# Rescheduling across Activation, Vector and Tensor engines in the second block: norm hand-over with filler matmuls, value copies, head-square sums, first logarithm pieces

A Trainium2 kernel in raw Bass, reviewed for correctness before it was run.

## The reference

~~~python
import jax, jax.numpy as jnp
from jax import lax
import numpy as np
D_MODEL = 1024
BATCH = 1
SEQ = 512
DEPTH = 2
N_HEADS = 16
N_KV_HEADS = 2
HEAD_DIM = 64
GROUP = N_HEADS // N_KV_HEADS
ROT_DIM = HEAD_DIM // 4
ROPE_THETA = 500000.0
WINDOW = 128
BLOCK = 128
CONV_CH = D_MODEL // 2
CONV_WIDTH = 31
D_FF = -(-(8 * D_MODEL) // (3 * 256)) * 256
EPS = 1e-6
Q_W = N_HEADS * HEAD_DIM
KV_W = N_KV_HEADS * HEAD_DIM
IN_W = Q_W + 2 * KV_W + 2 * CONV_CH + 2 * D_MODEL
SPLITS = tuple(int(s) for s in np.cumsum([Q_W, KV_W, KV_W, CONV_CH, CONV_CH, D_MODEL])[:])
def rmsnorm(x, g):
    xf = x.astype(jnp.float32)
    y = xf * lax.rsqrt(jnp.mean(xf * xf, axis=-1, keepdims=True) + EPS)
    return (y * g.astype(jnp.float32)).astype(x.dtype)
def layernorm(x, g, b):
    xf = x.astype(jnp.float32)
    mu = jnp.mean(xf, axis=-1, keepdims=True)
    var = jnp.mean(jnp.square(xf - mu), axis=-1, keepdims=True)
    y = (xf - mu) * lax.rsqrt(var + EPS)
    return (y * g.astype(jnp.float32) + b.astype(jnp.float32)).astype(x.dtype)
def rope_tables(seq):
    inv_freq = ROPE_THETA ** (-jnp.arange(0, ROT_DIM, 2, dtype=jnp.float32) / ROT_DIM)
    ang = jnp.arange(seq, dtype=jnp.float32)[:, None] * inv_freq[None, :]
    return jnp.cos(ang), jnp.sin(ang)
def partial_rope(x, cos, sin):
    half = ROT_DIM // 2
    c = cos[None, :, None, :].astype(x.dtype)
    s = sin[None, :, None, :].astype(x.dtype)
    x1, x2, xp = x[..., :half], x[..., half:ROT_DIM], x[..., ROT_DIM:]
    return jnp.concatenate([x1 * c - x2 * s, x2 * c + x1 * s, xp], axis=-1)
def sliding_window_attention(q, k, v, sinks):
    B, T = q.shape[0], q.shape[1]
    nb = T // BLOCK
    qb = q.reshape(B, nb, BLOCK, N_KV_HEADS, GROUP, HEAD_DIM)
    def band(t):
        tp = jnp.pad(t, ((0, 0), (BLOCK, 0), (0, 0), (0, 0)))
        tp = tp.reshape(B, nb + 1, BLOCK, N_KV_HEADS, HEAD_DIM)
        return jnp.concatenate([tp[:, :-1], tp[:, 1:]], axis=2)
    kb, vb = band(k), band(v)
    scale = HEAD_DIM ** -0.5
    s = jnp.einsum('bnqkgd,bnskd->bnkgqs', qb, kb,
                   preferred_element_type=jnp.float32) * scale
    qi = jnp.arange(BLOCK)[:, None]
    sj = jnp.arange(2 * BLOCK)[None, :]
    rel = qi + BLOCK - sj
    kpos = jnp.arange(nb)[:, None, None] * BLOCK - BLOCK + sj
    mask = (rel >= 0) & (rel < WINDOW) & (kpos >= 0)
    s = jnp.where(mask[None, :, None, None], s, -jnp.inf)
    sink = sinks.astype(jnp.float32).reshape(N_KV_HEADS, GROUP)[None, None, :, :, None, None]
    m = jnp.maximum(jnp.max(s, axis=-1, keepdims=True), sink)
    p = jnp.exp(s - m)
    p = p / (jnp.sum(p, axis=-1, keepdims=True) + jnp.exp(sink - m))
    o = jnp.einsum('bnkgqs,bnskd->bnqkgd', p.astype(v.dtype), vb)
    return o.reshape(B, T, N_HEADS * HEAD_DIM)
def conformer_conv(u, ug, w_dw, b_dw, ln_g, ln_b, w_pw):
    a = u * jax.nn.sigmoid(ug)
    y = lax.conv_general_dilated(
        a, w_dw[:, None, :].astype(a.dtype), window_strides=(1,),
        padding=[(CONV_WIDTH - 1, 0)],
        dimension_numbers=('NWC', 'WIO', 'NWC'),
        feature_group_count=CONV_CH) + b_dw.astype(a.dtype)
    y = layernorm(y, ln_g, ln_b)
    y = jax.nn.silu(y)
    return jnp.einsum('btc,cd->btd', y, w_pw)
def first_inputs(seed: int = 0) -> dict:
    key = jax.random.key(seed)
    ks = jax.random.split(key, 16)
    f32 = jnp.float32
    def nrm(k, shape, scale):
        return jax.random.normal(k, shape, f32) * scale
    return {
        "x": nrm(ks[0], (BATCH, SEQ, D_MODEL), 1.0),
        "norm_mix": 1.0 + nrm(ks[1], (DEPTH, D_MODEL), 0.02),
        "w_in": nrm(ks[2], (DEPTH, D_MODEL, IN_W), D_MODEL ** -0.5),
        "q_norm": 1.0 + nrm(ks[3], (DEPTH, HEAD_DIM), 0.02),
        "k_norm": 1.0 + nrm(ks[4], (DEPTH, HEAD_DIM), 0.02),
        "sinks": nrm(ks[5], (DEPTH, N_HEADS), 0.5),
        "conv_w": nrm(ks[6], (DEPTH, CONV_WIDTH, CONV_CH), CONV_WIDTH ** -0.5),
        "conv_b": nrm(ks[7], (DEPTH, CONV_CH), 0.02),
        "conv_ln_g": 1.0 + nrm(ks[8], (DEPTH, CONV_CH), 0.02),
        "conv_ln_b": nrm(ks[9], (DEPTH, CONV_CH), 0.02),
        "w_conv_out": nrm(ks[10], (DEPTH, CONV_CH, D_MODEL), CONV_CH ** -0.5),
        "w_out": nrm(ks[11], (DEPTH, D_MODEL, D_MODEL), D_MODEL ** -0.5),
        "norm_ffn": 1.0 + nrm(ks[12], (DEPTH, D_MODEL), 0.02),
        "w_gate_up": nrm(ks[13], (DEPTH, D_MODEL, 2 * D_FF), D_MODEL ** -0.5),
        "w_down": nrm(ks[14], (DEPTH, D_FF, D_MODEL), D_FF ** -0.5),
    }
def first_block(x, norm_mix, w_in, q_norm, k_norm, sinks, conv_w, conv_b, conv_ln_g,
              conv_ln_b, w_conv_out, w_out, norm_ffn, w_gate_up, w_down):
    B, T = x.shape[0], x.shape[1]
    cos, sin = rope_tables(T)
    for l in range(DEPTH):
        h = rmsnorm(x, norm_mix[l])
        proj = jnp.einsum('btd,de->bte', h, w_in[l])
        q, k, v, u, ug, ga, gb = jnp.split(proj, SPLITS, axis=-1)
        q = q.reshape(B, T, N_HEADS, HEAD_DIM)
        k = k.reshape(B, T, N_KV_HEADS, HEAD_DIM)
        v = v.reshape(B, T, N_KV_HEADS, HEAD_DIM)
        q = partial_rope(rmsnorm(q, q_norm[l]), cos, sin)
        k = partial_rope(rmsnorm(k, k_norm[l]), cos, sin)
        a_out = sliding_window_attention(q, k, v, sinks[l])
        c_out = conformer_conv(u, ug, conv_w[l], conv_b[l], conv_ln_g[l],
                               conv_ln_b[l], w_conv_out[l])
        merged = jax.nn.sigmoid(ga) * a_out + jax.nn.sigmoid(gb) * c_out
        x = x + jnp.einsum('btd,de->bte', merged, w_out[l])
        h2 = rmsnorm(x, norm_ffn[l])
        gu = jnp.einsum('btd,df->btf', h2, w_gate_up[l])
        g, up = jnp.split(gu, 2, axis=-1)
        x = x + jnp.einsum('btf,fd->btd', jax.nn.silu(g) * up, w_down[l])
    return x
DEPTH_2 = 1
EXPAND = 2
D_MIX = EXPAND * D_MODEL
D_SSD = D_MIX // 2
D_SB = D_MIX - D_SSD
N_SSD_HEADS = D_SSD // HEAD_DIM
N_SB_HEADS = D_SB // HEAD_DIM
SSD_GROUPS = 2
SSD_STATE = 128
CONV_WIDTH_2 = 4
D_CONV = D_SSD + 2 * SSD_GROUPS * SSD_STATE
SSD_CHUNK = 128
SB_BLOCK = 128
D_FF_2 = -(-8 * D_MODEL // (3 * 256)) * 256
N_MOD = 6
IN_SPLITS = [int(s) for s in np.cumsum([D_SSD, D_CONV, N_SSD_HEADS, D_SB, D_SB])]
D_IN_PROJ = IN_SPLITS[-1] + D_SB
def rms_norm(x, w):
    xf = x.astype(jnp.float32)
    y = xf * lax.rsqrt(jnp.mean(xf * xf, axis=-1, keepdims=True) + EPS)
    return (y * w.astype(jnp.float32)).astype(x.dtype)
def causal_depthwise_conv(u, w, b):
    out = lax.conv_general_dilated(
        u, w[:, None, :], window_strides=(1,), padding=[(CONV_WIDTH_2 - 1, 0)],
        dimension_numbers=("NWC", "WIO", "NWC"), feature_group_count=u.shape[-1])
    return out + b
def ssd_chunked(x, dt, a, b_mat, c_mat):
    bsz, seq, n_heads, p = x.shape
    g, n = b_mat.shape[2], b_mat.shape[3]
    e = n_heads // g
    nc, t = seq // SSD_CHUNK, SSD_CHUNK
    xg = (x * dt[..., None]).reshape(bsz, nc, t, g, e, p)
    a_dt = jnp.moveaxis((a * dt).reshape(bsz, nc, t, g, e), 2, -1)
    a_cs = jnp.cumsum(a_dt, axis=-1)
    bm = b_mat.reshape(bsz, nc, t, g, n)
    cm = c_mat.reshape(bsz, nc, t, g, n)
    idx = jnp.arange(t)
    causal = idx[:, None] >= idx[None, :]
    seg = a_cs[..., :, None] - a_cs[..., None, :]
    decay = jnp.exp(jnp.where(causal, seg, -jnp.inf))
    scores = jnp.einsum("bclgn,bcsgn->bcgls", cm, bm)
    y_diag = jnp.einsum("bcgls,bcgels,bcsgep->bclgep", scores, decay, xg)
    decay_states = jnp.exp(a_cs[..., -1:] - a_cs)
    states = jnp.einsum("bclgn,bcgel,bclgep->bcgepn", bm, decay_states, xg)
    chunk_decay = jnp.exp(a_cs[..., -1])
    def step(carry, inp):
        st, dec = inp
        return carry * dec[..., None, None] + st, carry
    init = jnp.zeros_like(states[:, 0])
    _, prev_states = lax.scan(step, init, (jnp.moveaxis(states, 1, 0), jnp.moveaxis(chunk_decay, 1, 0)))
    prev_states = jnp.moveaxis(prev_states, 0, 1)
    y_off = jnp.einsum("bclgn,bcgepn,bcgel->bclgep", cm, prev_states, jnp.exp(a_cs))
    return (y_diag + y_off).reshape(bsz, seq, n_heads, p)
def ssd_mixer(z, xbc, dt_raw, conv_w, conv_b, dt_bias, a_log, d_skip, norm_w):
    bsz, seq, _ = z.shape
    f32 = jnp.float32
    xbc = jax.nn.silu(causal_depthwise_conv(xbc, conv_w, conv_b)).astype(f32)
    xs = xbc[..., :D_SSD]
    bm = xbc[..., D_SSD:D_SSD + SSD_GROUPS * SSD_STATE].reshape(bsz, seq, SSD_GROUPS, SSD_STATE)
    cm = xbc[..., D_SSD + SSD_GROUPS * SSD_STATE:].reshape(bsz, seq, SSD_GROUPS, SSD_STATE)
    xh = xs.reshape(bsz, seq, N_SSD_HEADS, HEAD_DIM)
    dt = jax.nn.softplus(dt_raw.astype(f32) + dt_bias.astype(f32))
    a = -jnp.exp(a_log.astype(f32))
    y = ssd_chunked(xh, dt, a, bm, cm) + d_skip.astype(f32)[:, None] * xh
    y = y.reshape(bsz, seq, D_SSD) * jax.nn.silu(z.astype(f32))
    yg = y.reshape(bsz, seq, SSD_GROUPS, D_SSD // SSD_GROUPS)
    yg = yg * lax.rsqrt(jnp.mean(yg * yg, axis=-1, keepdims=True) + EPS)
    return (yg.reshape(bsz, seq, D_SSD) * norm_w.astype(f32)).astype(z.dtype)
def stick_breaking_mixer(q, k, v, q_norm_w, k_norm_w):
    bsz, seq, _ = q.shape
    f32 = jnp.float32
    q = rms_norm(q.reshape(bsz, seq, N_SB_HEADS, HEAD_DIM), q_norm_w).astype(f32).transpose(0, 2, 1, 3)
    k = rms_norm(k.reshape(bsz, seq, N_SB_HEADS, HEAD_DIM), k_norm_w).astype(f32).transpose(0, 2, 1, 3)
    vh = v.reshape(bsz, seq, N_SB_HEADS, HEAD_DIM).astype(f32).transpose(0, 2, 1, 3)
    scale = HEAD_DIM ** -0.5
    outs = []
    for blk in range(seq // SB_BLOCK):
        start, end = blk * SB_BLOCK, (blk + 1) * SB_BLOCK
        qb, kp, vp = q[:, :, start:end], k[:, :, :end], vh[:, :, :end]
        logits = jnp.einsum("bhqd,bhkd->bhqk", qb, kp) * scale
        t_pos = start + jnp.arange(SB_BLOCK)
        s_pos = jnp.arange(end)
        strict = s_pos[None, :] < t_pos[:, None]
        log_rem = jnp.where(strict, jax.nn.log_sigmoid(-logits), 0.0)
        log_between = lax.cumsum(log_rem, axis=3, reverse=True) - log_rem
        weights = jnp.where(strict, jnp.exp(jax.nn.log_sigmoid(logits) + log_between), 0.0)
        outs.append(jnp.einsum("bhqk,bhkd->bhqd", weights, vp))
    o = jnp.concatenate(outs, axis=2)
    return o.transpose(0, 2, 1, 3).reshape(bsz, seq, D_SB).astype(v.dtype)
def second_inputs(seed: int = 0) -> dict:
    key = jax.random.key(seed)
    ks = jax.random.split(key, 24)
    f32 = jnp.float32
    nrm = lambda k, shape, s: jax.random.normal(k, shape, f32) * s
    dt0 = jnp.exp(jax.random.uniform(ks[8], (DEPTH_2, N_SSD_HEADS), f32,
                                     float(np.log(1e-3)), float(np.log(1e-1))))
    dt_bias = dt0 + jnp.log(-jnp.expm1(-dt0))
    return {
        "x": nrm(ks[0], (BATCH, SEQ, D_MODEL), 1.0),
        "c": nrm(ks[1], (BATCH, D_MODEL), 1.0),
        "w_ada": nrm(ks[2], (DEPTH_2, D_MODEL, N_MOD * D_MODEL), 0.5 * D_MODEL ** -0.5),
        "b_ada": nrm(ks[3], (DEPTH_2, N_MOD * D_MODEL), 0.01),
        "norm1_w": 1.0 + nrm(ks[4], (DEPTH_2, D_MODEL), 0.02),
        "w_in": nrm(ks[5], (DEPTH_2, D_MODEL, D_IN_PROJ), D_MODEL ** -0.5),
        "conv_w": nrm(ks[6], (DEPTH_2, CONV_WIDTH_2, D_CONV), CONV_WIDTH_2 ** -0.5),
        "conv_b": nrm(ks[7], (DEPTH_2, D_CONV), 0.01),
        "dt_bias": dt_bias,
        "a_log": jnp.log(jax.random.uniform(ks[9], (DEPTH_2, N_SSD_HEADS), f32, 1.0, 16.0)),
        "d_skip": 1.0 + nrm(ks[10], (DEPTH_2, N_SSD_HEADS), 0.02),
        "ssd_norm_w": 1.0 + nrm(ks[11], (DEPTH_2, D_SSD), 0.02),
        "q_norm_w": 1.0 + nrm(ks[12], (DEPTH_2, HEAD_DIM), 0.02),
        "k_norm_w": 1.0 + nrm(ks[13], (DEPTH_2, HEAD_DIM), 0.02),
        "w_out": nrm(ks[14], (DEPTH_2, D_MIX, D_MODEL), D_MIX ** -0.5),
        "norm2_w": 1.0 + nrm(ks[15], (DEPTH_2, D_MODEL), 0.02),
        "w_gate": nrm(ks[16], (DEPTH_2, D_MODEL, D_FF_2), D_MODEL ** -0.5),
        "w_up": nrm(ks[17], (DEPTH_2, D_MODEL, D_FF_2), D_MODEL ** -0.5),
        "w_down": nrm(ks[18], (DEPTH_2, D_FF_2, D_MODEL), D_FF_2 ** -0.5),
    }
def second_block(x, c, w_ada, b_ada, norm1_w, w_in, conv_w, conv_b, dt_bias, a_log, d_skip,
              ssd_norm_w, q_norm_w, k_norm_w, w_out, norm2_w, w_gate, w_up, w_down):
    cond = jax.nn.silu(c)
    for layer in range(DEPTH_2):
        mod = (cond @ w_ada[layer] + b_ada[layer])[:, None, :]
        sh1, sc1, g1, sh2, sc2, g2 = jnp.split(mod, N_MOD, axis=-1)
        h = rms_norm(x, norm1_w[layer]) * (1.0 + sc1) + sh1
        proj = h @ w_in[layer]
        z, xbc, dt_raw, q, k, v = jnp.split(proj, IN_SPLITS, axis=-1)
        y_ssd = ssd_mixer(z, xbc, dt_raw, conv_w[layer], conv_b[layer], dt_bias[layer],
                          a_log[layer], d_skip[layer], ssd_norm_w[layer])
        y_sb = stick_breaking_mixer(q, k, v, q_norm_w[layer], k_norm_w[layer])
        mix = jnp.concatenate([y_ssd, y_sb], axis=-1) @ w_out[layer]
        x = x + g1 * mix
        h = rms_norm(x, norm2_w[layer]) * (1.0 + sc2) + sh2
        ffn = (jax.nn.silu(h @ w_gate[layer]) * (h @ w_up[layer])) @ w_down[layer]
        x = x + g2 * ffn
    return x
def setup_inputs(seed=0):
    out = dict(first_inputs(seed))
    for name, value in second_inputs(seed + 1).items():
        if name != "x":
            out[name + "_2"] = value
    return out
def reference(
    x, norm_mix, w_in, q_norm, k_norm, sinks, conv_w, conv_b, conv_ln_g, conv_ln_b, w_conv_out,
    w_out, norm_ffn, w_gate_up, w_down, c_2, w_ada_2, b_ada_2, norm1_w_2, w_in_2, conv_w_2,
    conv_b_2, dt_bias_2, a_log_2, d_skip_2, ssd_norm_w_2, q_norm_w_2, k_norm_w_2, w_out_2,
    norm2_w_2, w_gate_2, w_up_2, w_down_2,
):
    x = first_block(
        x, norm_mix, w_in, q_norm, k_norm, sinks, conv_w, conv_b, conv_ln_g, conv_ln_b,
        w_conv_out, w_out, norm_ffn, w_gate_up, w_down,
    )
    return second_block(
        x, c_2, w_ada_2, b_ada_2, norm1_w_2, w_in_2, conv_w_2, conv_b_2, dt_bias_2, a_log_2,
        d_skip_2, ssd_norm_w_2, q_norm_w_2, k_norm_w_2, w_out_2, norm2_w_2, w_gate_2, w_up_2,
        w_down_2,
    )
_drawn_inputs = setup_inputs
def setup_inputs(seed=0):
    import zlib
    import numpy as np
    out = dict(_drawn_inputs(seed))
    spreads = {}
    factors = {'norm_mix': 4.391,
     'q_norm': 8.0,
     'k_norm': 8.0,
     'sinks': 8.0,
     'conv_b': 2.93,
     'conv_ln_g': 5.027,
     'conv_ln_b': 5.571,
     'norm_ffn': 2.827,
     'b_ada_2': 5.878,
     'norm1_w_2': 8.0,
     'conv_b_2': 64.0,
     'd_skip_2': 200.0,
     'ssd_norm_w_2': 173.07,
     'q_norm_w_2': 80.627,
     'k_norm_w_2': 86.918,
     'norm2_w_2': 22.727}
    for name, (base, spread) in spreads.items():
        noise = np.random.default_rng([zlib.crc32(name.encode()), seed]).standard_normal(out[name].shape)
        drawn = base * np.exp(spread * noise) if base else spread * noise
        out[name] = __import__('jax').numpy.asarray(drawn.astype(out[name].dtype))
    for name, factor in factors.items():
        out[name] = (out[name] * factor).astype(out[name].dtype)
    return out
~~~

## The kernel before

This version passed the check below.

Parts that the change does not touch are left out, as marked.

~~~python
import concourse.bass as bass
from concourse import mybir
from contextlib import ExitStack
F32, F32R, BF16, I32 = mybir.dt.float32, mybir.dt.float32r, mybir.dt.bfloat16, mybir.dt.int32
ACT, ALU = mybir.ActivationFunctionType, mybir.AluOpType
AX = mybir.AxisListType
P, T, D = 128, 512, 1024
KT = D // P
BLK = T // P
DEPTH = 2
HD, NH = 64, 16
FT = 22
CT, TAPS = 4, 31
EPS = 1e-6
NEG = -1.0e30
RW, RR = 4, 2
C_U, C_K, C_Q, C_V, C_GATE, C_CO, C_WO, C_GU, C_DN = 0, 8, 9, 17, 18, 34, 38, 46, 90
C_LAYER = 112
B_DT, B_XBC, B_Z, B_V, B_Q, B_K, B_WO, B_GU, B_DN = 0, 1, 13, 21, 29, 37, 45, 61, 105
C_BLOCK2 = C_LAYER * DEPTH
N_CHUNKS = C_BLOCK2 + 127
def columns(spec):
# ... lines 23 to 27 left out
LAYER_PARAMS, LAYER_COLS = columns([("norm_mix", KT), ("norm_ffn", KT), ("qk_gain", 9), ("sink", NH),
                                    ("conv_w", CT * TAPS), ("conv_b", CT), ("ln_g", CT), ("ln_b", CT)])
XT = 12
MIX_PARAMS, MIX_COLS = columns([("c", KT), ("b_ada", 48), ("norm1", KT), ("norm2", KT), ("conv_w", XT * 4),
                                ("conv_b", XT), ("dt_bias", 1), ("a_log", 1), ("d_skip", KT), ("ssd_norm", KT),
                                ("q_gain", 1), ("k_gain", 1)])
N_PARAMS = LAYER_COLS * DEPTH + MIX_COLS
CONSTS, N_CONSTS = columns([("ident", P), ("ones", P), ("halves", 64), ("later", P), ("keep", P), ("swap", P),
                            ("cos", T), ("sin", T)])
def build(nc, x_t, stream, ada, params, consts, masks, out_t):
    ctx = ExitStack()
    with ctx:
        def sb(name, shape, dt=F32, on=ctx):
            return on.enter_context(nc.sbuf_tensor(name, shape, dt))
        def stage(name):
            return ctx.enter_context(nc.semaphore(name))
# ... lines 44 to 52 left out
        raw = sb("raw", [P, RR, D])
        wh, wl = sb("wh", [P, RW, D], F32R), sb("wl", [P, RW, D], F32R)
        tmp = sb("tmp", [P, 6, T])
        par, cst = sb("par", [P, N_PARAMS]), sb("cst", [P, N_CONSTS])
# ... lines 57 to 86 left out
        with ExitStack() as region:
            ah, al = sb("ah", [P, FT * T], F32R, region), sb("al", [P, FT * T], F32R, region)
        with ExitStack() as region:
            xc = sb("xc", [P, XT, T], F32, region)
# ... lines 91 to 117 left out
        bank = ctx.enter_context(nc.psum_tensor("bank", [P, 8, T], F32))
# ... lines 119 to 121 left out
        SB_AT, SB_ALL, SB_FIRST = {0: 0, 1: 512, 2: 896, 3: 1152}, 1280, 896
        SB_BANK = [{j: (3 * e + min(j, 2)) * T + (2 * P if j == 3 else 0) for j in range(BLK)} for e in range(2)]
# ... lines 124 to 139 left out
        hh_ready, hl_ready = stage("hh_ready"), stage("hl_ready")
        x_new = stage("x_new")
        lin_free = stage("lin_free")
        k_wide, k_spread, k_swapped, k_ready, q_swapped = (stage(n) for n in ("k_wide", "k_spread", "k_swapped", "k_ready", "q_swapped"))
# ... lines 144 to 195 left out
        SQ_MIX, SQ_QK, SQ_LN, SQ_FFN, SQ_LAYER = 0, 8, 17, 21, 29
        M_U, M_K, M_KSPREAD, M_KSWAP, M_V, M_VT, M_GU, M_LAYER = 0, 8, 14, 17, 26, 28, 29, 73
        M_Q = [9, 10, 12, 15, 18, 20, 22, 24]
        M_SWAP = [11, 13, 16, 19, 21, 23, 25, 27]
        EARLY_GATES, AHEAD = 2, 2
        CO_FROM = 13
        ROOTS = 5
        KSUM, QSUM = 4, 16
        CB, MB, SB, RB = C_BLOCK2, DEPTH * M_LAYER, DEPTH * SQ_LAYER, ROOTS * DEPTH
        M_DT, M_XBC, M_Z, M_SQ, M_OUT = 0, 1, 13, 21, 37
        S_NORM1, S_SSD, S_HEADS, S_NORM2 = 0, 8, 16, 32
        N1, N2 = 2 * DEPTH, 2 * DEPTH + 1
        XN = 16 * DEPTH
        SSD_EARLY, SSD_STEP = 14, 6
        TAPS_U, TAPS_Q = [2, 3, 4, 2, 4, 5], [5, 4, 3, 4, 5, 5, 5, 5]
        SPLIT = 20
        PRODUCTS = [(0, j) for j in range(SPLIT)] + [(1, j) for j in range(TAPS)]
        N_ADDS = len(PRODUCTS) - 2
        PRODUCTS_AT = {2: 3, C_K: 2, C_Q: 4, C_V: 4, C_GATE: 2, C_GATE + 1: 3, C_GATE + 2: 2}
        PRODUCTS_AT |= {i: 2 for i in range(3, C_K)} | {i: 3 for i in range(C_Q + 1, C_V)}
        ADDS_AT = {2: 1, C_K: 2, C_V: 4, C_GATE: 2, C_GATE + 1: 4, C_GATE + 2: 2}
        ADDS_AT |= {i: 2 for i in range(3, C_K)} | {i: 3 for i in range(C_Q, C_V)}
        LN_TMP = [0, 1, 4, 5]
        LN_SUM, LN_MEAN, LN_SQUARES, LN_VAR, LN_ROOT, LN_NORM, LN_TANH, LN_HI, LN_REST = 2, 4, 5, 6, 7, 8, 10, 11, 12
        PAIRS = NH // 2
        def piece(t, p, e):
            return 4 * t + 2 * p + e
        def ssd_blocks(t):
            return range(SSD_EARLY, 22) if t == 0 else range(SSD_STEP * t + 16, SSD_STEP * t + 22)
        def ssd_tile_after(t, i):
            n = ssd_blocks(t)[i] + 1
            return n // KT - 1 if n % KT == 0 else None
        v_tmp = [root, acs_t]
        y_squares = [xc[:, 8, :], xc[:, 9, :]]
        pick = block_sum[:, 0:NH]
        within = [[tmp[:, 2, :], tmp[:, 3, :]], [cos, sin]]
        across = [tmp[:, 4, :], tmp[:, 5, :]]
        SQUARES_IN = {0: {}, 1: {}, 2: {6: 0}, 3: {3: 1, 6: 2}} | {i: {6: i - 1} for i in range(4, 16)}
        ROOTS_AT = {0: [], 1: [], 2: [0], 3: [1, 2]} | {i: [i - 1] for i in range(4, 16)}
        NORMS_AT = {0: [], 1: [], 2: [0, 1]} | {i: [i - 1] for i in range(3, 16)}
        HEAD_BANK = [4 + j % 4 if j < 12 else 4 + j % 2 for j in range(16)]
        HEAD_FREE = {j: j - 3 if j < 14 else j - 1 for j in range(4, 16)} | {12: 9, 13: 10}
        SSD_BANK = {1: 7}
        MG2 = MB + M_OUT
        END_AT = 2 * BLK * NH
        acc_of = lambda i: bank[:, 4 + i % 3, :]
        half_cols = [slice(0, T // 2), slice(T // 2, T)]
        norm2_root = [bank[:, 5, half_cols[0]], bank[:, 6, half_cols[1]]]
        norm2_sum = [bank[:, 4, half_cols[0]], bank[:, 7, half_cols[1]]]
        norm1_squares = [xc[:, i, :] for i in range(KT)]
        norm1_gained = xg[:, :, :].rearrange("p a b -> p (a b)").rearrange("p (a b) -> p a b", b=T)
        norm1_root = [bank[:, 5, half_cols[0]], bank[:, 7, half_cols[1]]]
        norm1_sum = [bank[:, 4, half_cols[0]], bank[:, 6, half_cols[1]]]
        RSTD_AT = END_AT + BLK * NH
        norm1_shift = [bank[:, (MB + 2 + u % 2) % 4, half_cols[u // 2]] for u in range(4)]
        def group(g):
            return g % 4, g // 4
        block = ctx.enter_context(nc.Block())
        @block.sync
        def _(sp):
# ... lines 256 to 273 left out
            for t in range(KT):
                sp.wait_ge(x_new, XN + 8 + t + 1)
                sp.dma_start(out_t[:, t, :], x[:, t, :]).then_inc(stored, 16)
            sp.wait_ge(stored, 16 * KT)
        @block.gpsimd
        def _(pool):
            def rest(c, slot, raw_slot):
                pool.wait_ge(hi_ready, c + 1)
                nc.gpsimd.tensor_tensor(wl[:, slot, :], raw[:, raw_slot, :], wh[:, slot, :].bitcast(F32),
                                        ALU.subtract).then_inc(lo_ready, 1)
            def rests(first, end):
# ... lines 285 to 302 left out
            for l in range(DEPTH):
                c0 = l * C_LAYER
                rests(done, c0 + C_U + 2 + RW)
                p = 0
# ... lines 307 to 324 left out
            def square_rest(i):
                item = SB + S_HEADS + i
                pool.wait_ge(sq_ready, item + 1)
                nc.gpsimd.tensor_tensor(square_lo[:, i % 2, :], tmp[:, item % 2, :], square_hi[:, i % 2, :].bitcast(F32), ALU.subtract).then_inc(square_split, 1)
            rests(done, CB + B_V + RW)
            for t in range(KT):
                c = CB + B_V + t + RW
                if t == KT - 1:
                    add_y_square(t)
# ... lines 334 to 378 left out
        def _(act):
# ... lines 380 to 385 left out
            n_chunks = N_CHUNKS
            def round_chunk(c, wait_used=True):
                if isinstance(c, int) and c >= n_chunks:
                    return
                return round_slot(c, c % RW, c % RR, 16 * (c // RR + 1), wait_used)
            def round_slot(c, slot, raw_slot, landed, wait_used=True):
                act.wait_ge(raw_in[raw_slot], landed)
                if wait_used:
                    act.wait_ge(used, c - (RW - 1))
                af(wh[:, slot, :], raw[:, raw_slot, :], ACT.Copy).then_inc(hi_ready, 1)
            def square(item, src):
                if item >= 2:
# ... lines 398 to 413 left out
            link(af(touched[:, :], eps[:, :], ACT.Sqrt))
            round_chunk(0, False)
            act.wait_ge(params_in, 16)
            first_gained(0)
# ... lines 418 to 428 left out
            for l in range(DEPTH):
                c0, m0, s0 = l * C_LAYER, l * M_LAYER, l * SQ_LAYER
                if l:
                    for t in range(KT):
                        act.wait_ge(x_new, 16 * l - 8 + t + 1)
                        af(hh[:, t, :], x[:, t, :], ACT.Copy, scale=par_l(l, "norm_mix", t)).then_inc(hh_ready, 1)
                    for t in range(KT):
# ... lines 436 to 453 left out
                for t in range(CT):
                    round_chunk(c0 + C_U + 2 * t + RW)
                    act.wait_ge(lin_free, m0 + M_U + 2 * t + 1)
                    af(tmp[:, 2 + t % 2, :], tmp[:, 2 + t % 2, :], ACT.Tanh, scale=0.5).then_inc(half_tanh, 1)
                    round_chunk(c0 + C_U + 2 * t + 1 + RW)
                    if t >= 1:
                        products(2 * t)
                        products(2 * t + 1)
                act.wait_ge(used, c0 + C_K + 1)
                round_chunk(c0 + C_K + RW)
                act.wait_ge(lin_free, m0 + M_K + 1)
                square(s0 + SQ_QK, k[:, :])
                products(C_K)
                for t in range(KT):
                    act.wait_ge(used, c0 + C_Q + t + 1)
                    round_chunk(c0 + C_Q + t + RW)
                    act.wait_ge(lin_free, m0 + M_Q[t] + 1)
                    square(s0 + SQ_QK + 1 + t, bank[:, M_Q[t] % 4, :])
                    if t == 0:
                        root_of(s0 + SQ_QK + 1, k_root[:, :], bank[:, 4, KSUM:KSUM + 2 * BLK], 1.0 / HD)
                    products(C_Q + t)
                round_chunk(c0 + C_V + RW)
                act.wait_ge(sq_used, s0 + SQ_QK + 9)
                for n in range(BLK):
# ... lines 478 to 480 left out
                def gate(g):
# ... lines 482 to 484 left out
                    af(th[:, 1 - g // 8, g % 8, :], tmp[:, 2 + g % 2, :], ACT.Tanh, scale=0.5).then_inc(gate_tanh, 1)
                    round_chunk(c0 + C_GATE + g + RW)
                for g in range(EARLY_GATES):
                    gate(g)
# ... lines 489 to 511 left out
                def after_out(i):
                    act.wait_ge(used, c0 + C_CO + i + 1)
                    round_chunk(c0 + C_CO + i + RW)
                exps(0)
                exps(1)
# ... lines 517 to 578 left out
                for t in range(KT):
                    act.wait_ge(used, c0 + C_WO + t + 1)
                    round_chunk(c0 + C_WO + t + RW)
                    act.wait_ge(x_new, 16 * l + t + 1)
                    square(s0 + SQ_FFN + t, x[:, t, :])
                    af(hh[:, t, :], x[:, t, :], ACT.Copy, scale=par_l(l, "norm_ffn", t)).then_inc(hh_ready, 1)
# ... lines 585 to 588 left out
                with act.Fori(0, FT // 2) as i:
                    for p in range(2):
# ... lines 591 to 594 left out
                        act.wait_ge(ffn_act, i * 2 + (pg + p + 1))
                        af(ah[:, bass.ts(i * 2 + p, T)], tmp[:, 4 + p, :], ACT.Copy).then_inc(ah_ready, 1)
                        s = (cg + 2 * p + 1) % RW
                        round_slot(i * 4 + (cg + 2 * p + 1 + RW), s, s % RR, i * 32 + 16 * ((cg + 2 * p + 1 + RW) // RR + 1))
# ... lines 599 to 605 left out
                for kk in range(FT - 1 if l + 1 < DEPTH else FT - 2):
                    round_chunk(c0 + C_DN + kk + RW)
                    for a in range(2 + 3 * kk // 2, min(24, 2 + 3 * (kk + 1) // 2)):
                        load_ada(a)
# ... lines 610 to 613 left out
            def norm1_root_of(h):
                act.wait_ge(sum_ready, N1 + 1 + h)
                af(norm1_root[h], norm1_sum[h], ACT.Sqrt, bias=eps[:, :], scale=1.0 / D).then_inc(root_ready, 1)
            link(af(touched[:, :], eps[:, :], ACT.Sqrt))
            act.wait_ge(mod_ready, 2)
            for t in range(6):
                act.wait_ge(x_new, XN - 8 + t + 1)
                norm1_square(t, slice(0, T)).then_inc(sq_ready, 1)
                norm1_gain(t)
            act.wait_ge(x_down_half, 1)
            norm1_square(6, half_cols[0])
            act.wait_ge(x_down_half, 2)
            norm1_square(7, half_cols[0]).then_inc(sq_ready, 1)
            norm1_root_of(0)
            for u in range(2 * KT):
                h, t = u // KT, u % KT
                act.wait_ge(xn_ready, u + 1)
                af(hh[:, t, half_cols[h]], norm1_shift[u % 4], ACT.Copy).then_inc(hh_ready, 1)
                if u == 0:
                    act.wait_ge(x_new, XN)
                    norm1_square(6, half_cols[1])
                    norm1_square(7, half_cols[1]).then_inc(sq_ready, 1)
                if u in (2, 3):
                    norm1_gain(u + 4)
                if u in (4, 6):
                    round_chunk(CB + 2 + (u - 4) // 2)
                if u == KT - 1:
                    norm1_root_of(1)
            af(neg_a[:, :], par_m("a_log"), ACT.Exp).then_inc(neg_a_ready, 1)
            def silu_xc(i):
                act.wait_ge(xc_conv, i + 1)
                af(xc[:, i, :], acc_of(i), ACT.Silu, bias=par_m("conv_b", i)).then_inc(xc_ready, 1)
            for i in range(XT + 1):
                act.wait_ge(used, CB + B_DT + i + 1)
                round_chunk(CB + B_DT + i + RW)
                if i == 3:
                    act.wait_ge(lin_free, MB + M_DT + 1)
# ... lines 651 to 676 left out
                af(bank[:, 4 + g, :], bank[:, 4 + g, :], ACT.Sqrt, bias=eps[:, :], scale=1.0 / (D // 2)).then_inc(root_ready, 1)
            for t in range(KT):
                if t == KT - 1:
                    exp_within(0)
                    exp_across(0)
                act.wait_ge(used, CB + B_Z + t + 1)
                round_chunk(CB + B_Z + t + RW)
                act.wait_ge(lin_free, MB + M_Z + t + 1)
                af(z[:, t, :], z[:, t, :], ACT.Silu).then_inc(z_ready, 1)
                if t == 0:
                    for g in range(2):
                        act.wait_ge(bn_turned, g + 1)
                        af(bn[:, g, :, :].rearrange("p a b -> p (a b)"), bank[:, 4 + g, :], ACT.Copy).then_inc(bn_out, 1)
            def copy_v(t):
                act.wait_ge(used, CB + B_V + t + 1)
                if t >= 2:
                    act.wait_ge(v2_turned, t - 1)
                af(v_tmp[t % 2][:, :], bank[:, 6, :], ACT.Copy).then_inc(v2_copied, 1)
                round_chunk(CB + B_V + t + RW)
            def put_v(t):
                act.wait_ge(v2_turned, t + 1)
                for b in range(BLK):
                    last = af(v2[:, b, t * P:t * P + P], bank[:, 7, b * P:b * P + P], ACT.Copy, scale=rstd_col[:, b:b + 1])
                last.then_inc(v2_out, 1)
            for t in range(1, KT):
                exp_within(t)
                exp_across(t)
                copy_v(t - 1)
                if t == KT - 1:
                    y_root(0)
                if t == 1:
                    act.wait_ge(state_out, 3)
                put_v(t - 1)
                y_square(t - 1)
            copy_v(KT - 1)
            y_square(KT - 1)
            def head_square(i):
                item, src = SB + S_HEADS + i, q2[:, i, :] if i < 8 else k2[:, i - 8, :]
                act.wait_ge(lin_free, MB + M_SQ + i + 1)
                act.wait_ge(sq_used, item - 1)
                af(square_hi[:, i % 2, :], src, ACT.Square)
                af(tmp[:, item % 2, :], src, ACT.Square).then_inc(sq_ready, 1)
                act.wait_ge(used, CB + B_Q + i + 1)
                round_chunk(CB + B_Q + i + RW)
            for t in range(KT):
                if t == 4:
                    y_root(1)
                    put_v(KT - 1)
                    head_square(0)
                act.wait_ge(y_normed, t + 1)
                af(sh_[:, t, :], z[:, t, :], ACT.Copy).then_inc(ssdh_ready, 1)
            def head_root_of(j):
                act.wait_ge(sq_used, SB + S_HEADS + j + 1)
                af(bank[:, HEAD_BANK[j], :], bank[:, HEAD_BANK[j], :], ACT.Sqrt, bias=eps[:, :], scale=1.0 / HD).then_inc(head_root, 1)
            for i in range(16):
                for j in ROOTS_AT[i]:
                    head_root_of(j)
                if i:
                    head_square(i)
            head_root_of(15)
            act.wait_ge(used, CB + B_WO + 1)
            round_chunk(CB + B_WO + RW)
            def heads_out(t):
                act.wait_ge(o_ready, t + 1)
                af(oh[:, t, :], bank[:, 7, :], ACT.Copy).then_inc(oh_ready, 1)
            act.preload_act_table_set("natural_log_exp_and_others")
            def log_of(t, p):
                for heads in [(0,), (1,)] if p else [(0, 1)]:
                    for e in heads:
                        act.wait_ge(abs_ready, piece(t, p, e) + 1)
                        af(log1p[e][:, part_at[p]], log1p[e][:, part_at[p]], ACT.Exp, scale=-1.0).then_inc(log_exp, 1)
                    for e in heads:
                        act.wait_ge(log_exp, piece(t, p, e) + 1)
                        af(log1p[e][:, part_at[p]], log1p[e][:, part_at[p]], ACT.Ln, bias=1.0).then_inc(log1p_ready, 1)
            def weights(t, p):
                for e in range(2):
                    act.wait_ge(cum_ready, piece(t, p, e) + 1)
                    af(weight[:, e, part_at[p]], logit[e][p], ACT.Exp).then_inc(weight_ready, 1)
            log_of(0, 0)
            for t in range(PAIRS):
                log_of(t, 1)
                if t:
                    act.wait_ge(o_ready, t)
                weights(t, 0)
                if t:
                    heads_out(t - 1)
                if t + 1 < PAIRS:
                    log_of(t + 1, 0)
                weights(t, 1)
                for i in range(len(ssd_blocks(t))):
                    m = ssd_tile_after(t, i)
                    if m is not None:
                        act.wait_ge(used, CB + B_WO + m + 1)
                        round_chunk(CB + B_WO + m + RW)
            heads_out(PAIRS - 1)
            link(af(touched[:, :], eps[:, :], ACT.Sqrt))
            act.wait_ge(mod_ready, 4)
            def gain_of(t):
                af(x_gained[:, t, :], x[:, t, :], ACT.Copy, scale=mod_gain[:, 1, t:t + 1]).then_inc(gained, 1)
            def last_square(h):
                af(tmp[:, (SB + S_NORM2 + KT - 1) % 2, half_cols[h]], x[:, KT - 1, half_cols[h]], ACT.Square).then_inc(sq_ready, 1)
            def norm2_root_of(h):
                act.wait_ge(sum_ready, N2 + 2 + h)
                af(norm2_root[h], norm2_sum[h], ACT.Sqrt, bias=eps[:, :], scale=1.0 / D).then_inc(root_ready, 1)
            for t in range(KT - 1):
                act.wait_ge(x_new, XN + t + 1)
                square(SB + S_NORM2 + t, x[:, t, :])
                gain_of(t)
                round_chunk(CB + B_WO + KT + t + RW)
            act.wait_ge(sq_used, SB + S_NORM2 + KT - 2)
            act.wait_ge(x_half, 1)
            last_square(0)
            norm2_root_of(0)
            for u in range(2 * KT):
# ... lines 791 to 793 left out
                if u == 1:
                    act.wait_ge(x_new, XN + KT)
                    last_square(1)
                if u == 3:
                    gain_of(KT - 1)
                if u == 5:
                    round_chunk(CB + B_WO + 2 * KT + RW - 1)
                if u == KT - 1:
                    norm2_root_of(1)
            cg, pg = CB + B_GU, DEPTH * FT
            with act.Fori(0, FT // 2) as i:
                for p in range(2):
# ... lines 806 to 810 left out
                    act.wait_ge(ffn_act, i * 2 + (pg + p + 1))
                    af(ah[:, bass.ts(i * 2 + p, T)], tmp[:, 4 + p, :], ACT.Copy).then_inc(ah_ready, 1)
            for kk in range(FT):
                round_chunk(CB + B_DN + kk + RW)
        @block.vector
        def _(dve):
# ... lines 817 to 843 left out
            for l in range(DEPTH):
                c0, m0 = l * C_LAYER, l * M_LAYER
                def gained_rest(nu, t, gain):
                    dve.wait_ge(hh_ready, 8 * nu + t + 1)
# ... lines 848 to 1096 left out
                for t in range(KT):
                    dve.wait_ge(used, c0 + C_WO + t + 1)
                    tt(x[:, t, :], x[:, t, :], bank[:, t % 4, :], ALU.add).then_inc(x_new, 1)
                    if t >= 1:
                        add_square(l * SQ_LAYER + SQ_FFN, t - 1)
# ... lines 1102 to 1106 left out
                with dve.Fori(0, FT // 2) as i:
                    for p in range(2):
# ... lines 1109 to 1118 left out
                        dve.wait_ge(ah_ready, i * 2 + (pg + p + 1))
                        tt(al[:, bass.ts(i * 2 + p, T)], tmp[:, 4 + p, :], ah[:, bass.ts(i * 2 + p, T)].bitcast(F32), ALU.subtract).then_inc(al_ready, 1)
                dve.wait_ge(cond_ready, 1)
                for a in range(24):
# ... lines 1123 to 1145 left out
                def down_added(t):
                    if t < KT - 1:
                        dve.wait_ge(down_ready, (KT - 1) * l + t + 1)
                    else:
                        dve.wait_ge(used, c0 + C_LAYER)
                    tt(x[:, t, :], x[:, t, :], bank[:, t, :], ALU.add).then_inc(x_new, 1)
                def add_norm1_square(t):
                    dve.wait_ge(sq_ready, SB + S_NORM1 + t + 1)
                    if t > 1:
                        dve.wait_ge(square_sums, t - 1)
                    tt(norm1_squares[0], norm1_squares[0], norm1_squares[t], ALU.add).then_inc(square_sums, 1)
                def half_added(t, h):
                    at = half_cols[h]
                    return tt(x[:, t, at], x[:, t, at], bank[:, t, at], ALU.add)
                if l + 1 == DEPTH:
                    for t in range(6):
                        down_added(t)
                        if t >= 2:
                            add_norm1_square(t - 1)
                    dve.wait_ge(down_half, 1)
                    half_added(6, 0).then_inc(x_down_half, 1)
                    dve.wait_ge(down_half, 2)
                    half_added(7, 0).then_inc(x_down_half, 1)
                    add_norm1_square(5)
                    dve.wait_ge(down_ready, (KT - 1) * (l + 1))
                    half_added(6, 1).then_inc(x_new, 1)
                    dve.wait_ge(used, c0 + C_LAYER)
                    half_added(7, 1).then_inc(x_new, 1)
                else:
                    down_added(0)
                    down_added(1)
                    gained_rest(2 * l + 2, 0, par_l(l + 1, "norm_mix", 0))
                    for t in range(2, 6):
                        down_added(t)
                    gained_rest(2 * l + 2, 1, par_l(l + 1, "norm_mix", 1))
                    down_added(6)
                    down_added(7)
            def norm1_shifted(u):
                h, t = u // KT, u % KT
                dve.wait_ge(gained, t + 1)
                if t == 0:
                    dve.wait_ge(root_ready, RB + 1 + h)
                if u >= 4:
                    dve.wait_ge(hl_ready, 8 * N1 + u - 3)
                stt(norm1_shift[u % 4], norm1_root[h], mod[:, t:t + 1], norm1_gained[:, t, half_cols[h]], ALU.mult, ALU.add).then_inc(xn_ready, 1)
            def norm1_rest(u):
                h, t = u // KT, u % KT
                dve.wait_ge(hh_ready, 8 * N1 + u + 1)
                tt(hl[:, t, half_cols[h]], norm1_shift[u % 4], hh[:, t, half_cols[h]].bitcast(F32), ALU.subtract).then_inc(hl_ready, 1)
            norm1_shifted(0)
            norm1_shifted(1)
            for u in range(2 * KT):
                norm1_rest(u)
                if u + 2 < 2 * KT:
                    norm1_shifted(u + 2)
            for h in range(2):
                invert(rstd[:, half_cols[h]], norm1_root[h])
            link(nc.vector.memset(pre[:, :, 0:3], 0.0))
            dve.wait_ge(used, CB + B_DT + 1)
            link(tt(dt_t[:, :], bank[:, (MB + M_DT) % 4, :], rstd[:, :], ALU.mult))
            ts(dt_t[:, :], dt_t[:, :], par_m("dt_bias"), None, ALU.add).then_inc(lin_free, 1)
            dt_n, acs_n = dt_acs[:, 0, :, :], dt_acs[:, 1, :, :]
            for i in range(XT):
                s, acc = i % 2, acc_of(i)
                dve.wait_ge(used, CB + B_XBC + i + 1)
                tt(pre[:, s, 3:], bank[:, (MB + M_XBC + i) % 4, :], rstd[:, :], ALU.mult).then_inc(lin_free, 1)
                dve.wait_ge(lin_free, MB + M_XBC + i + 1)
                if i >= 3:
                    dve.wait_ge(xc_ready, i - 2)
                link(ts(acc, pre[:, s, 0:T], par_m("conv_w", 4 * i), None, ALU.mult))
                for j in range(1, 4):
                    last = stt(acc, pre[:, s, j:j + T], par_m("conv_w", 4 * i + j), acc, ALU.mult, ALU.add)
# ... lines 1218 to 1399 left out
            for t in range(KT - 1):
                dve.wait_ge(used, CB + B_WO + KT + t + 1)
                stt(x[:, t, :], bank[:, t % 4, :], mod[:, 16 + t:17 + t], x[:, t, :], ALU.mult, ALU.add).then_inc(x_new, 1)
                add_square(SB + S_NORM2, t)
            def last_x(h, b):
# ... lines 1405 to 1425 left out
            dve.wait_ge(used, CB + B_WO + 2 * KT)
            last_x(1, 6).then_inc(x_new, 1)
            shifted(2)
            shifted(3)
# ... lines 1430 to 1436 left out
            with dve.Fori(0, FT // 2) as i:
                for p in range(2):
# ... lines 1439 to 1446 left out
                    dve.wait_ge(ah_ready, i * 2 + (pg + p + 1))
                    tt(al[:, bass.ts(i * 2 + p, T)], tmp[:, 4 + p, :], ah[:, bass.ts(i * 2 + p, T)].bitcast(F32), ALU.subtract).then_inc(al_ready, 1)
            for t in range(KT):
                if t < KT - 1:
                    dve.wait_ge(down_ready, (KT - 1) * DEPTH + t + 1)
                else:
                    dve.wait_ge(used, N_CHUNKS)
                stt(x[:, t, :], bank[:, t, :], mod[:, 40 + t:41 + t], x[:, t, :], ALU.mult, ALU.add).then_inc(x_new, 1)
        @block.tensor
        def _(pe):
# ... lines 1457 to 1508 left out
            for l in range(DEPTH):
                c0, m0, s0 = l * C_LAYER, l * M_LAYER, l * SQ_LAYER
                def lin(c, m, before=lambda kk: None):
                    if m >= 4:
                        pe.wait_ge(lin_free, m0 + m - 3)
                    elif l:
                        pe.wait_ge(x_new, 16 * l - 8 + m + 1)
                    tile(c, c % RW, m % 4, hh, hl, before)
                def with_inputs(kk):
# ... lines 1518 to 1533 left out
                if l:
                    shared_tiles(c0 + C_U, range(3), inputs_and_sum, lambda s: pe.wait_ge(x_new, 16 * l - 8 + s + 1))
                else:
                    for s, kk in [(0, 0), (0, 1), (0, 2), (1, 0), (1, 1), (1, 2)] + [(s, kk) for kk in range(3, KT) for s in range(2)]:
# ... lines 1538 to 1673 left out
                for m in range(2, KT):
                    if m >= 4:
                        pe.wait_ge(x_new, 16 * l + m - 3)
                    c = c0 + C_WO + m
                    tile(c, c % RW, m % 4, mh, ml)
                cg, mg = c0 + C_GU, m0 + M_GU
                for s in range(4):
                    pe.wait_ge(x_new, 16 * l + 4 + (M_GU + s) % 4 + 1)
                    tile(cg + s, (cg + s) % RW, (M_GU + s) % 4, hh, hl,
                         (lambda kk: pe.wait_ge(hl_ready, 16 * l + 8 + kk + 1)) if s == 0 else lambda kk: None)
# ... lines 1684 to 1690 left out
                def down(c, slot, at, start, stop, banks_free=None):
                    pe.wait_ge(lo_ready, c + 1)
                    for m in [4, 5, 6, 7, 0, 1, 2, 3] if start else range(KT):
                        if start and m == 0:
                            pe.wait_ge(*banks_free)
                        last = three(bank[:, m, :], slot, m, ah[:, at], al[:, at], start, stop)
                        if stop and m < KT - 1:
                            last.then_inc(down_ready, 1)
# ... lines 1699 to 1712 left out
            def last_two(m, first, width):
                ends = []
                for kk in (FT - 2, FT - 1):
                    at = slice(kk * T + first, kk * T + first + width)
                    slot, w, dst = (cd + kk) % RW, slice(m * P, m * P + P), bank[:, m, first:first + width]
                    mm(dst, wh[:, slot, w], ah[:, at], start=False, stop=first > 0, skip_group_check=first > 0)
                    mm(dst, wh[:, slot, w], al[:, at], start=False, stop=first > 0, skip_group_check=first > 0)
                    ends.append(mm(dst, wl[:, slot, w], ah[:, at], start=False, stop=first > 0 or kk == FT - 1, skip_group_check=first > 0))
                return ends
            pe.wait_ge(lo_ready, cd + FT)
            for m in range(6):
                last_two(m, 0, T)[1].then_inc(down_ready, 1)
            for m in (6, 7):
                last_two(m, 0, T // 2)[1].then_inc(down_half, 1)
            pe.wait_ge(x_down_half, 1)
            last_two(6, T // 2, T // 2)[1].then_inc(down_ready, 1)
            turn = nc.tensor.transpose
            def norm1_sums(h):
                if h == 0:
                    pe.wait_ge(square_sums, 5)
                mm(norm1_sum[h], ones, norm1_squares[0][:, half_cols[h]], start=True, stop=False).then_inc(sq_used, 4)
                pe.wait_ge(sq_ready, SB + S_NORM1 + KT - 1 + h)
                mm(norm1_sum[h], ones, norm1_squares[6][:, half_cols[h]], start=False, stop=False)
                mm(norm1_sum[h], ones, norm1_squares[7][:, half_cols[h]], start=False, stop=True).then_inc(sum_ready, 1)
            pe.wait_ge(x_new, XN - 8 + 5)
            norm1_sums(0)
            pe.wait_ge(x_down_half, 2)
            for end in last_two(7, T // 2, T // 2):
                end.then_inc(used, 1)
            def lin(c, m, before=lambda kk: None):
                pe.wait_ge(lin_free, m - 3)
                tile(c, c % RW, m % 4, hh, hl, before)
            for u in range(2 * KT):
                h, kk = u // KT, u % KT
                pe.wait_ge(hl_ready, 8 * N1 + u + 1)
                if u == 4:
                    norm1_sums(1)
                for i in range(2):
                    if u == 0:
                        pe.wait_ge(lo_ready, CB + i + 1)
                    last = three(bank[:, (MB + i) % 4, half_cols[h]], (CB + i) % RW, kk, hh[:, kk, half_cols[h]], hl[:, kk, half_cols[h]], kk == 0, kk == KT - 1)
                    if u == 2 * KT - 1:
                        last.then_inc(used, 1)
            pe.wait_ge(x_new, XN)
            for i in range(2, XT + 1):
                if i == 7:
                    pe.wait_ge(dt_ready, 1)
                    for w, src in enumerate((dt_t[0:NH, :], acs_t[0:NH, :])):
# ... lines 1761 to 1830 left out
            def half_v(h):
                t = h // 2
                c = CB + B_V + t
                if h % 2 == 0:
                    pe.wait_ge(lo_ready, c + 1)
# ... lines 1836 to 1882 left out
            def between(i):
                def put(kk):
                    if i == 0 and kk == 6:
                        turn_v(KT - 1)
                        sum_y(1)
                    if kk in SQUARES_IN[i]:
                        head_squares(SQUARES_IN[i][kk])
                return put
            for i in range(16):
# ... lines 1892 to 1994 left out
            for t in range(KT - 1):
                if t >= 4:
                    pe.wait_ge(x_new, XN + t - 3)
                def with_heads(kk):
                    if kk == 2:
# ... lines 2000 to 2010 left out
            pe.wait_ge(lo_ready, c + 1)
            pe.wait_ge(x_new, XN + KT - 4)
            pe.wait_ge(ssd_added, KT)
            for h, b in enumerate([(KT - 1) % 4, 6]):
# ... lines 2015 to 2020 left out
            for u in range(2 * KT):
# ... lines 2022 to 2025 left out
                for i in range(3):
                    if u == 0:
                        pe.wait_ge(lo_ready, cg + i + 1)
                        pe.wait_ge(x_new, XN + KT - 1)
                    last = three(bank[:, i, half_cols[h]], (cg + i) % RW, kk, hh[:, kk, half_cols[h]], hl[:, kk, half_cols[h]], kk == 0, kk == KT - 1)
                    if u == 2 * KT - 1:
                        last.then_inc(used, 1)
            pe.wait_ge(x_new, XN + KT)
            tile(cg + 3, (cg + 3) % RW, 3, hh, hl)
            with pe.Fori(1, FT // 2) as i:
# ... lines 2036 to 2121 left out
def kernel(**inputs):
# ... lines 2123 to 2127 left out
    for name, a in arrange(inputs).items():
        a = np.ascontiguousarray(a)
        arrays[name] = a
        args.append(nc.dram_tensor(name, a.shape, mybir.dt.from_np(a.dtype), kind="ExternalInput").ap())
    args.append(nc.dram_tensor("out_t", (P, KT, T), F32, kind="ExternalOutput").ap())
# ... lines 2133 to 2137 left out
~~~

## The change

The change shortens stalls at several hand-overs without altering the arithmetic. The last half-tile residual add moves behind the first normalised half-tile, so the norm chain starts sooner. Eight discarded matmuls keep TensorE busy while it waits for the first projection inputs. The first value copy, the head-square sums and the first pair's weight exponentials are also reordered, so that each engine meets its operands closer to when they are ready.

~~~diff
--- before.py
+++ after.py
@@ -229,10 +229,10 @@
         y_squares = [xc[:, 8, :], xc[:, 9, :]]
         pick = block_sum[:, 0:NH]
         within = [[tmp[:, 2, :], tmp[:, 3, :]], [cos, sin]]
         across = [tmp[:, 4, :], tmp[:, 5, :]]
-        SQUARES_IN = {0: {}, 1: {}, 2: {6: 0}, 3: {3: 1, 6: 2}} | {i: {6: i - 1} for i in range(4, 16)}
-        ROOTS_AT = {0: [], 1: [], 2: [0], 3: [1, 2]} | {i: [i - 1] for i in range(4, 16)}
+        SQUARES_IN = {0: {}, 1: {}, 2: {6: 0}, 3: {3: 1}} | {i: {2: i - 2} for i in range(4, 8)} | {8: {2: 6, 6: 7}} | {i: {6: i - 1} for i in range(9, 16)}
+        ROOTS_AT = {0: [], 1: []} | {i: [i - 2] for i in range(2, 8)} | {8: [6, 7]} | {i: [i - 1] for i in range(9, 16)}
         NORMS_AT = {0: [], 1: [], 2: [0, 1]} | {i: [i - 1] for i in range(3, 16)}
         HEAD_BANK = [4 + j % 4 if j < 12 else 4 + j % 2 for j in range(16)]
         HEAD_FREE = {j: j - 3 if j < 14 else j - 1 for j in range(4, 16)} | {12: 9, 13: 10}
         SSD_BANK = {1: 7}
@@ -628,9 +628,9 @@
             for u in range(2 * KT):
                 h, t = u // KT, u % KT
                 act.wait_ge(xn_ready, u + 1)
                 af(hh[:, t, half_cols[h]], norm1_shift[u % 4], ACT.Copy).then_inc(hh_ready, 1)
-                if u == 0:
+                if u == 1:
                     act.wait_ge(x_new, XN)
                     norm1_square(6, half_cols[1])
                     norm1_square(7, half_cols[1]).then_inc(sq_ready, 1)
                 if u in (2, 3):
@@ -691,25 +691,29 @@
                 act.wait_ge(used, CB + B_V + t + 1)
                 if t >= 2:
                     act.wait_ge(v2_turned, t - 1)
                 af(v_tmp[t % 2][:, :], bank[:, 6, :], ACT.Copy).then_inc(v2_copied, 1)
-                round_chunk(CB + B_V + t + RW)
             def put_v(t):
                 act.wait_ge(v2_turned, t + 1)
                 for b in range(BLK):
                     last = af(v2[:, b, t * P:t * P + P], bank[:, 7, b * P:b * P + P], ACT.Copy, scale=rstd_col[:, b:b + 1])
                 last.then_inc(v2_out, 1)
             for t in range(1, KT):
+                if t == 1:
+                    copy_v(0)
                 exp_within(t)
                 exp_across(t)
-                copy_v(t - 1)
+                if t > 1:
+                    copy_v(t - 1)
+                round_chunk(CB + B_V + t - 1 + RW)
                 if t == KT - 1:
                     y_root(0)
                 if t == 1:
                     act.wait_ge(state_out, 3)
                 put_v(t - 1)
                 y_square(t - 1)
             copy_v(KT - 1)
+            round_chunk(CB + B_V + KT - 1 + RW)
             y_square(KT - 1)
             def head_square(i):
                 item, src = SB + S_HEADS + i, q2[:, i, :] if i < 8 else k2[:, i - 8, :]
                 act.wait_ge(lin_free, MB + M_SQ + i + 1)
@@ -739,10 +743,10 @@
             def heads_out(t):
                 act.wait_ge(o_ready, t + 1)
                 af(oh[:, t, :], bank[:, 7, :], ACT.Copy).then_inc(oh_ready, 1)
             act.preload_act_table_set("natural_log_exp_and_others")
-            def log_of(t, p):
-                for heads in [(0,), (1,)] if p else [(0, 1)]:
+            def log_of(t, p, sets):
+                for heads in sets:
                     for e in heads:
                         act.wait_ge(abs_ready, piece(t, p, e) + 1)
                         af(log1p[e][:, part_at[p]], log1p[e][:, part_at[p]], ACT.Exp, scale=-1.0).then_inc(log_exp, 1)
                     for e in heads:
@@ -751,18 +755,20 @@
             def weights(t, p):
                 for e in range(2):
                     act.wait_ge(cum_ready, piece(t, p, e) + 1)
                     af(weight[:, e, part_at[p]], logit[e][p], ACT.Exp).then_inc(weight_ready, 1)
-            log_of(0, 0)
+            log_of(0, 0, [(0, 1)])
             for t in range(PAIRS):
-                log_of(t, 1)
+                log_of(t, 1, [(0,), (1,)] if t else [(0,)])
                 if t:
                     act.wait_ge(o_ready, t)
                 weights(t, 0)
+                if t == 0:
+                    log_of(t, 1, [(1,)])
                 if t:
                     heads_out(t - 1)
                 if t + 1 < PAIRS:
-                    log_of(t + 1, 0)
+                    log_of(t + 1, 0, [(0, 1)])
                 weights(t, 1)
                 for i in range(len(ssd_blocks(t))):
                     m = ssd_tile_after(t, i)
                     if m is not None:
@@ -1168,10 +1174,8 @@
                     half_added(7, 0).then_inc(x_down_half, 1)
                     add_norm1_square(5)
                     dve.wait_ge(down_ready, (KT - 1) * (l + 1))
                     half_added(6, 1).then_inc(x_new, 1)
-                    dve.wait_ge(used, c0 + C_LAYER)
-                    half_added(7, 1).then_inc(x_new, 1)
                 else:
                     down_added(0)
                     down_added(1)
                     gained_rest(2 * l + 2, 0, par_l(l + 1, "norm_mix", 0))
@@ -1195,8 +1199,11 @@
             norm1_shifted(0)
             norm1_shifted(1)
             for u in range(2 * KT):
                 norm1_rest(u)
+                if u == 0:
+                    dve.wait_ge(used, CB)
+                    half_added(7, 1).then_inc(x_new, 1)
                 if u + 2 < 2 * KT:
                     norm1_shifted(u + 2)
             for h in range(2):
                 invert(rstd[:, half_cols[h]], norm1_root[h])
@@ -1738,8 +1745,11 @@
             norm1_sums(0)
             pe.wait_ge(x_down_half, 2)
             for end in last_two(7, T // 2, T // 2):
                 end.then_inc(used, 1)
+            pe.wait_ge(x_new, XN - 1)
+            for _ in range(8):
+                mm(norm1_sum[1], wh[:, (CB + 1) % RW, 0:P], ah[:, 0:T // 2], start=True, stop=True)
             def lin(c, m, before=lambda kk: None):
                 pe.wait_ge(lin_free, m - 3)
                 tile(c, c % RW, m % 4, hh, hl, before)
             for u in range(2 * KT):
~~~

## The check

The check is the build for the chip, then a run in the instruction-level simulator with its race detector on. The run must end, and the outputs must be finite and agree with the reference within bounds. The ways it can end:

A. it passes
B. a data race: two accesses to the same memory (SBUF, PSUM or DRAM) that nothing orders, a PSUM bank conflict among them
C. a semaphore race: a wait that different increments can meet, or an increment or clear that is not ordered with a wait and can change what the wait sees
D. deadlock or hang: instructions wait on each other for ever, whether the build finds the cycle, the simulator stops, or the run times out
E. NaN or inf turns up in an output or on the way
F. wrong values: finite, but they differ from the reference by more than the check allows
G. a read of memory that was never written or still holds another tile's data, or an access out of bounds
H. the build refuses the kernel: no space, an operand or instruction that the hardware rules do not allow, or a check of the builder such as low-precision accumulation
I. the chip stops the program with an error

## The review, before the run

**Filler matmuls (new PSUM writer).** They write `norm1_sum[1]`, which is `bank[:, 6, 0:256]`.
- The last Vector read of bank 6 is `half_added(6, 1)`, which raises `x_new` to 31. `pe.wait_ge(x_new, XN - 1)` waits for exactly 31.
- Nothing else uses bank 6 until `norm1_sums(1)`, which restarts it with `start=True`. By the Trainium skill's PSUM page, a start clears bits only in its own bank and quadrants. No open sum lives in bank 6.
- The stationary operand is slot 225 % 4 = 1, chunk CB+1. It is rounded in the down loop at kk = 19 (c0+90+19+4 = c0+113 = CB+1). ACT does that before the squares whose `sq_ready` PE has already awaited in `norm1_sums(0)`, so the write is ordered. The slot's next writer, CB+5, waits for `used` ≥ CB+2.
- The moving operand `ah[:, 0:T // 2]` probably shares bytes with `xc[:, 0, 0:256]`, because the `ah` region is closed before `xc` is opened. Those bytes hold finite squares. Their last write is ordered by `square_sums` and by `x_new`, and the next write, `silu_xc(0)`, comes after PE's chunk CB+1. The product is discarded. The remaining risk is a simulator that objects to reading `xc` bytes through `ah`.

**Moved `half_added(7, 1)`.**
- `dve.wait_ge(used, CB)` has the same value, 224, as before.
- `used` reaches CB from `last_two(7, ...)`, which needs only `x_down_half` 2 and `norm1_sums(0)`. Neither needs the moved add.
- `norm1_rest(0)` needs `hh_ready` for u = 0. ACT now waits for `x_new` XN only after u = 1, and `xn_ready` 2 comes from `norm1_shifted(1)`, before the moved add. There is no cycle.
- Bank 7's second half is overwritten by `norm1_root_of(1)` only after `sum_ready`, `sq_ready` and `x_new` XN. `norm1_gain(6)` and `norm1_gain(7)` still follow that wait.

**Head squares.**
- The new `SQUARES_IN` covers j = 0..14 once and in order: 0, 1, then 2..5 in tiles 4..7, 6 and 7 in tile 8, 8..14 in tiles 9..15. `ROOTS_AT` matches, so `head_root` rises in order.
- `head_square(i)` needs `head_squares(i-2)`, now in tile i at kk = 2 for i = 4..8. It waits for tile i's `lin_free` anyway.
- Vector's norm(2) at i = 3 now waits for ACT's trip 4, which follows `head_square(3)` and so needs lin 3. The old norm(1) at i = 2 had the same shape (root in ACT trip 3, after `head_square(2)`). Vector must therefore already do lin before norms.
- Bank reuse: j = 7 in tile 8 needs `HEAD_FREE` 4, and norm(3) is done at i = 4.

**Value copies.** Every `round_chunk(CB + B_V + ...)` is still issued once: t-1 = 0..6, then KT-1. Only `copy_v(0)` changes place, ahead of `exp_within(1)`. That hangs only if PE needs the exponentials of step 1 before the second half of value tile 0. Step 0's exponentials were issued in the z loop, so this is unlikely, but PE's loop is not shown. `root`, the copy's target, shows no other use at this point.

**Logarithm pieces (least trusted place).** For t = 0 the increments stay in order: pieces 0, 1, 2, then 3. `weights(0, 0)` needs `cum_ready` 1 and 2, and now runs before piece 3's logarithm. If the reverse sum of part 0 included part 1's columns, `cum_ready` 2 would need piece 3 and the engines would lock. The layout widths (512, 384, 256, 128) allow either assignment of key blocks to parts. The existing pipeline puts other ACT work between each part's logarithm and its weights, and finishes part 0 first. That suits a part 0 that stands alone. From t = 1 on, the order is the old one.

**Numerics, shapes, build.** Values are unchanged. The filler operands have the dtype and 256-column width of existing calls.

A 0.63, B 0.06, C 0.02, D 0.14, E 0.01, F 0.02, G 0.08, H 0.03, I 0.01

Forecast: A

## The result

The version read memory that it had not written, or went out of bounds.

~~~text
RuntimeError: Attempt to read data for sbuf tensor ah (id: 62) accessed memory that's potentially conflicting with
  - xc (line 41, 
~~~

## The repair

A later version passed the same check. Against the failing version:

~~~diff
--- before.py
+++ after.py
@@ -1742,19 +1742,19 @@
                 mm(norm1_sum[h], ones, norm1_squares[6][:, half_cols[h]], start=False, stop=False)
                 mm(norm1_sum[h], ones, norm1_squares[7][:, half_cols[h]], start=False, stop=True).then_inc(sum_ready, 1)
             pe.wait_ge(x_new, XN - 8 + 5)
             norm1_sums(0)
             pe.wait_ge(x_down_half, 2)
             for end in last_two(7, T // 2, T // 2):
                 end.then_inc(used, 1)
             pe.wait_ge(x_new, XN - 1)
             for _ in range(8):
-                mm(norm1_sum[1], wh[:, (CB + 1) % RW, 0:P], ah[:, 0:T // 2], start=True, stop=True)
+                mm(norm1_sum[1], wh[:, (CB + 1) % RW, 0:P], wh[:, (CB + 1) % RW, 0:T // 2], start=True, stop=True)
             def lin(c, m, before=lambda kk: None):
                 pe.wait_ge(lin_free, m - 3)
                 tile(c, c % RW, m % 4, hh, hl, before)
             for u in range(2 * KT):
                 h, kk = u // KT, u % KT
                 pe.wait_ge(hl_ready, 8 * N1 + u + 1)
                 if u == 4:
                     norm1_sums(1)
                 for i in range(2):
~~~

## Why

**The fault.** The filler matmuls take their moving operand from a tensor whose bytes had already been handed to another one:

`mm(norm1_sum[1], wh[:, (CB + 1) % RW, 0:P], ah[:, 0:T // 2], start=True, stop=True)`

`ah` is allocated inside one `with ExitStack() as region:` block. That block closes, and the next one allocates `xc`. The two tensors therefore use the same space at different times. The allocator's addresses are not printed, but the tool's message, as far as it is printed, names this pair: a read of `ah` that meets `xc`.

**Order of events.**
1. At the end of layer 1 the Activation engine runs `norm1_square(t, slice(0, T))`. The name `norm1_squares` stands for `[xc[:, i, :] for i in range(KT)]`, so these writes go to `xc`.
2. The Vector engine adds squares 1 to 5 into `norm1_squares[0]`, which is `xc[:, 0, :]`, and raises `square_sums` five times.
3. The Tensor engine passes `pe.wait_ge(square_sums, 5)` in `norm1_sums(0)`. From here the whole of `xc[:, 0, :]` holds squares.
4. It runs `last_two(7, T // 2, T // 2)`, passes `pe.wait_ge(x_new, XN - 1)`, and issues the fillers, which read `ah` columns 0 to 255.

If both regions start at the same address, those columns are `xc[:, 0, 0:256]`, written in steps 1 and 2. The simulator will not let these bytes be read under the name `ah`.

**Why `last_two` may still read `ah`.** It uses only `kk` equal to `FT - 2` and `FT - 1`, which are columns 20 × 512 = 10240 and up. `xc` has 12 × 512 = 6144 columns. By then `xc` has taken over the head of `ah`, and it does not reach the part that `last_two` reads. The earlier version made the same `last_two` reads and passed.

**The repair.** One operand changes: `ah[:, 0:T // 2]` becomes `wh[:, (CB + 1) % RW, 0:T // 2]`. This slot already supplies the stationary operand. It has type F32R, as `ah` has, and the read is 256 columns wide as before. It holds the rounded chunk CB+1, which the Activation engine wrote before the squares that `norm1_sums(0)` waits for. The values do not matter, because `norm1_sums(1)` starts its sum anew with `start=True`. The read of bytes that belong to `xc` is gone, so this is a cure and not a way round the check.

**What had nothing to do with it.** The moved `half_added(7, 1)`, the new `SQUARES_IN` and `ROOTS_AT`, the value copies, the split `log_of` and the wait on `XN - 1` all stand unchanged in the version that passed. So do the number of fillers and their destination. In particular, the feared lock in `log_of` did not occur.

**Not settled.** The message is cut off after `line 41,` and names neither the instruction nor the addresses. That the filler is the offending read rests on the repair, which alters that line alone.

## On a chip

Probably no harm, not run: in the code the stale name would read finite squares, ordered by `square_sums` before and by chunk CB+1 afterwards, and the product lands in a part of bank 6 that no printed line reads between the fillers and `norm1_sums(1)`, which starts over. The Trainium skill's PSUM page says that a first matmul overwrites the elements it writes, whatever they held. That the chip keeps no record of which tensor owns SBUF bytes is not shown by anything printed.

## The review in hindsight

The review named the cause and chose another letter. It wrote that the moving operand "probably shares bytes with `xc[:, 0, 0:256]`", and then set it aside: "The product is discarded. The remaining risk is a simulator that objects to reading `xc` bytes through `ah`." It checked that the bytes were finite and ordered, and gave the question of their owner little weight. The check also asks whose bytes they are.

The doubt could be closed from printed lines. The two `with ExitStack() as region:` blocks show the hand-over. `norm1_squares = [xc[:, i, :] for i in range(KT)]` with the wait for `square_sums` 5 shows that `xc[:, 0, :]` is already live. The columns in `last_two`, 10240 and up against the 6144 of `xc`, show that `xc` does not reach the part of `ah` that `last_two` reads. With that, G deserved far more than 0.08, and the filler, not `log_of`, was the place to trust least.

There is also a slip: `norm1_sum[1]` is `bank[:, 6, half_cols[1]]`, columns 256 to 511, not `bank[:, 6, 0:256]`. The wait on `XN - 1` covers those columns too, so nothing followed from it.

## What to carry to other kernels

When a matmul is added only to keep an engine busy, check its inputs as strictly as those of real work: a discarded result does not excuse a read of bytes that another tensor has taken over. Where allocation scopes open one after another, find for each old name the columns that the newer tensor has already overwritten at that point in the program. An operand that is live anyway, such as the weight slot already in use, is the safer choice. Ordered and finite is not yet legal: the simulator here also refused a read under one tensor's name of bytes that conflict with another's.
